# A change to a kernel

A Trainium2 kernel in Tile. Each change is traced through the code before it is run; then its result is given, and at the end why.

## The inputs

From the reference program:

~~~python
D_MODEL = 1024
BATCH = 1
SEQ = 1024
DEPTH = 1
GLA_HEADS = 4
GLA_DK = 64
GLA_DV = 128
GLA_RANK = 16
GLA_GATE_TEMP = 16.0
GLA_CHUNK = 64
GLA_WIDTH = GLA_HEADS * GLA_DV
DIFF_HEADS = 4
DIFF_DH = 64
DIFF_DV = 2 * DIFF_DH
DIFF_WIDTH = DIFF_HEADS * DIFF_DV
Q_BLOCK = 128
MIX_WIDTH = GLA_WIDTH + DIFF_WIDTH
REL_BUCKETS = 32
REL_MAX_DIST = 128
D_FF = 2816
CONV_WIDTH = 3
N_MOD = 6
EPS = 1e-6
IN_SIZES = (
    GLA_HEADS * GLA_DK,
    GLA_HEADS * GLA_DK,
    GLA_WIDTH,
    GLA_WIDTH,
    GLA_RANK,
    GLA_RANK,
    DIFF_HEADS * 2 * DIFF_DH,
    DIFF_HEADS * 2 * DIFF_DH,
    DIFF_WIDTH,
)
IN_TOTAL = sum(IN_SIZES)
kernel_name = "hymba_gla_diffattn_convffn_encoder"
_first_inputs = setup_inputs
_narrow_inputs = setup_inputs
~~~

The reference program's inputs, by name, type and shape:

~~~text
x: float32 [1, 1024, 1024]
c: float32 [1, 1024]
positions: int32 [1, 1024]
w_ada: float32 [1, 1024, 6144]
b_ada: float32 [1, 6144]
attn_norm_w: float32 [1, 1024]
w_in: float32 [1, 1024, 3104]
gla_dec_w_fwd: float32 [1, 16, 256]
gla_dec_b_fwd: float32 [1, 256]
gla_dec_w_bwd: float32 [1, 16, 256]
gla_dec_b_bwd: float32 [1, 256]
gla_norm_w: float32 [1, 512]
diff_lambda_q1: float32 [1, 64]
diff_lambda_k1: float32 [1, 64]
diff_lambda_q2: float32 [1, 64]
diff_lambda_k2: float32 [1, 64]
diff_norm_w: float32 [1, 128]
rel_bias_table: float32 [32, 4]
w_out: float32 [1, 1024, 1024]
ffn_norm_w: float32 [1, 1024]
w_up: float32 [1, 1024, 5632]
conv_w: float32 [1, 3, 5632]
conv_b: float32 [1, 5632]
w_down: float32 [1, 2816, 1024]
final_norm_w: float32 [1024]
~~~

## The kernel

This version passes the check below. Parts that the changes do not touch are left out, as marked.

~~~python
from contextlib import ExitStack
import concourse.bass as bass
import concourse.tile as tile
from concourse import mybir
from concourse.masks import make_identity
from concourse._compat import with_exitstack
F32 = mybir.dt.float32
F32R = mybir.dt.float32r
I32 = mybir.dt.int32
AF = mybir.ActivationFunctionType
ALU = mybir.AluOpType
AX = mybir.AxisListType
PSUM = bass.MemoryType.PSUM
P = 128
L = 1024
D = 1024
KT = D // P
NTT = L // P
TH = 512
GH = 4
DK = 64
DV = 128
RANK = 16
CH = 64
NCH = L // CH
DH_HEADS = 4
BUCKETS = 32
DFF = 2816
NFT = DFF // P
EPS = 1e-6
LAM_INIT = 0.2
INV_SQRT = 0.125
TEMP = 16.0
OFF_QG, OFF_KG, OFF_VG, OFF_RG = 0, 256, 512, 1024
OFF_LRF = 1536
OFF_QD, OFF_KD, OFF_VD = 1568, 2080, 2592
NREL = 2 * L - 1
PITCH = 2 * L
FAST_HEAD = P * (PITCH + 1) + PITCH
GEN0 = DH_HEADS * FAST_HEAD
GEN_BLK = P * PITCH
SK_SIZE = GEN0 + DH_HEADS * NTT * GEN_BLK
STARTS = [-(1 << 24), -90, -63, -45, -31, -22, -15, -11, -7, -6, -5, -4, -3, -2, -1, 0,
          1, 2, 3, 4, 5, 6, 7, 8, 12, 16, 23, 32, 46, 64, 91]
BUCKET_AT = [15, 14, 13, 12, 11, 10, 9, 8, 7, 6, 5, 4, 3, 2, 1, 0,
             17, 18, 19, 20, 21, 22, 23, 24, 25, 26, 27, 28, 29, 30, 31]
def run_all(gen):
    for _ in gen:
        pass
class Filler:
    def __init__(self, gens):
        self.gens = list(gens)
    def step(self, n=1):
        while n > 0 and self.gens:
            try:
                next(self.gens[0])
                n -= 1
            except StopIteration:
                self.gens.pop(0)
    def drain(self):
        while self.gens:
            self.step()
@with_exitstack
def hymba_kernel(ctx, tc, ins, bounds, out):
    nc = tc.nc
    V, S, G, T = nc.vector, nc.scalar, nc.gpsimd, nc.tensor
# ... lines 67 to 72 left out
    cp = ctx.enter_context(tc.tile_pool(name="cp", bufs=1))
    sp = ctx.enter_context(tc.tile_pool(name="sp", bufs=2))
    pp = ctx.enter_context(tc.tile_pool(name="pp", bufs=1, space=PSUM))
    heap = {}
    def open_heap(key, name, n, side, reuse="tile"):
        cm = tc.tile_pool(name=name, bufs=1, side=side, reuse_waits=reuse)
        heap[key] = (cm.__enter__(), n, cm)
    def close_heap(key):
        heap.pop(key)[2].__exit__(None, None, None)
    sk_t = tc.dram_tile([SK_SIZE], F32, name="sk")
    o_d = tc.dram_tile([2, 2, 2 * GH, P, TH], F32, name="o_d")
    lr_d = tc.dram_tile([64, L], F32, name="lr_d")
    gqk_d = tc.dram_tile([2, 2, P, L], F32, name="gqk_d")
    g2_d = tc.dram_tile([GH, 2, P, L], F32, name="g2_d")
    v_d = tc.dram_tile([GH, P, NTT, P], F32, name="v_d")
    r_d = tc.dram_tile([GH, P, L], F32, name="r_d")
    qk_d = tc.dram_tile([DH_HEADS, 2, 2, P, L], F32, name="qk_d")
    N_A, N_B, NRAW, NW = 20, 16, 2, 6
    open_heap("a", "heap_a", N_A, "left")
    open_heap("b", "heap_b", N_B, "right")
    def big(name, dt=F32, shape=None, key="a"):
        pool, n, _ = heap[key]
        return pool.tile(shape or [P, L], dt, name=name, tag="big_" + key, bufs=n)
    def half(name, dt=F32, shape=None, tag="half"):
        return sp.tile(shape or [P, TH], dt, name=name, tag=tag, bufs=5 if tag == "half" else 4)
    def raw_tile(name, shape=None):
        return sp.tile(shape or [P, 4, 256], F32, name=f"raw_{name}", tag="raw", bufs=NRAW)
    def w_tile(name, which, shape):
        return sp.tile(shape, F32R, name=f"w{which}_{name}", tag=f"w{which}", bufs=NW)
    def mm_ps(name, shape=None, tag="mm"):
        return pp.tile(shape or [P, TH], F32, name=name, tag=tag, bufs=2 if tag == "mm" else 1)
    def s_ps(name):
        return pp.tile([P, L], F32, name=name, tag="S", bufs=2)
    def small(name, n=1, bufs=4):
        return sp.tile([P, n], F32, name=name, tag=name.rstrip("0123456789_"), bufs=bufs)
    tsl = lambda i: slice(i * TH, (i + 1) * TH)
    psl = lambda i: slice(i * P, (i + 1) * P)
    F, B = slice(0, DK), slice(DK, P)
    ident = cp.tile([P, P], F32, name="ident")
    make_identity(nc, ident)
    ones = cp.tile([P, P], F32, name="ones")
    G.memset(ones, 1.0)
    inv_dv = cp.tile([P, P], F32, name="inv_dv")
    G.memset(inv_dv, 1.0 / DV)
    eps_c = cp.tile([P, 1], F32, name="eps_c")
    G.memset(eps_c, EPS)
    one_c = cp.tile([P, 1], F32, name="one_c")
    G.memset(one_c, 1.0)
    NPOS = 93
    pos_a = cp.tile([NPOS, 11], I32, name="pos_a")
    pos_b = cp.tile([NPOS, 11], I32, name="pos_b")
# ... lines 124 to 126 left out
    rows1 = cp.tile([81, P], F32, name="rows1")
    vec = lambda ap: ap.rearrange("(n p) -> n p", p=P)
    S.dma_start(out=rows1[0:8], in_=vec(ins["c"][0]))
    S.dma_start(out=rows1[8:16], in_=vec(ins["attn_norm_w"][0]))
    S.dma_start(out=rows1[16:24], in_=vec(ins["ffn_norm_w"][0]))
    S.dma_start(out=rows1[24:72], in_=vec(ins["b_ada"][0]))
    xt = [None] * NTT
    def load_x(t):
        xt[t] = big(f"x{t}")
        nc.sync.dma_start(out=xt[t], in_=x[psl(t), :])
    def load_ada(part, jj, tile_of):
        t = []
        for q in range(2):
            w = tile_of(f"wada{part}_{jj}_{q}")
            nc.sync.dma_start(
                out=w,
                in_=w_ada[tsl(q), part * D + jj * 256: part * D + (jj + 1) * 256]
                .rearrange("(k p) n -> p k n", p=P))
            t.append(w)
        return t
# ... lines 147 to 152 left out
    S.dma_start(out=rows1[72:76], in_=vec(ins["gla_norm_w"][0]))
    S.dma_start(out=rows1[76:77], in_=vec(ins["diff_norm_w"][0]))
    S.dma_start(out=rows1[77:81, 0:DK], in_=ins["gla_dec_b_fwd"][0].rearrange("(h d) -> h d", d=DK))
    S.dma_start(out=rows1[77:81, DK:P], in_=ins["gla_dec_b_bwd"][0].rearrange("(h d) -> h d", d=DK))
    hi_lo = []
    for nm, src in (("a", pos_a), ("b", pos_b)):
        part_i = cp.tile([NPOS, 11], I32, name=f"part_i{nm}")
        hi_f = cp.tile([NPOS, 11], F32, name=f"hi_f{nm}")
        lo_f = cp.tile([NPOS, 11], F32, name=f"lo_f{nm}")
        V.tensor_scalar(out=part_i, in0=src, scalar1=16, scalar2=None, op0=ALU.arith_shift_right)
        V.tensor_copy(out=hi_f, in_=part_i)
        V.tensor_scalar(out=part_i, in0=src, scalar1=65535, scalar2=None, op0=ALU.bitwise_and)
        V.tensor_copy(out=lo_f, in_=part_i)
        hi_lo.append((hi_f, lo_f))
    dpos = cp.tile([NPOS, 11], F32, name="dpos")
    dlo = cp.tile([NPOS, 11], F32, name="dlo")
    V.tensor_tensor(out=dpos, in0=hi_lo[1][0], in1=hi_lo[0][0], op=ALU.subtract)
    V.tensor_tensor(out=dlo, in0=hi_lo[1][1], in1=hi_lo[0][1], op=ALU.subtract)
    V.scalar_tensor_tensor(out=dpos, in0=dpos, scalar=65536.0, in1=dlo, op0=ALU.mult, op1=ALU.add)
    V.tensor_scalar(out=dlo, in0=dpos, scalar1=1.0, scalar2=None, op0=ALU.not_equal)
    nmis = cp.tile([NPOS, 1], F32, name="nmis")
    V.tensor_reduce(out=nmis, in_=dlo, axis=AX.X, op=ALU.max)
    mis_ps = mm_ps("mis_ps")
    T.matmul(mis_ps[0:1, 0:1], nmis, ones[0:NPOS, 0:1], start=True, stop=True)
    flag_f = cp.tile([1, 1], F32, name="flag_f")
    V.tensor_scalar(out=flag_f, in0=mis_ps[0:1, 0:1], scalar1=0.5, scalar2=None, op0=ALU.is_gt)
    flag_i = cp.tile([1, 1], I32, name="flag_i")
    V.tensor_copy(out=flag_i, in_=flag_f)
# ... lines 181 to 186 left out
    cols = cp.tile([P, 81], F32, name="cols")
    cps = mm_ps("cols_ps")
    T.transpose(cps[:, 0:81], rows1, ident[0:81, 0:81])
    V.tensor_copy(out=cols, in_=cps[:, 0:81])
    attn_w, ffn_w, b_ada = cols[:, 8:16], cols[:, 16:24], cols[:, 24:72]
    gla_w, diff_w, dec_b = cols[:, 72:76], cols[:, 76:77], cols[:, 77:81]
    silc = cp.tile([P, 8], F32, name="silc")
    S.activation(silc, cols[:, 0:8], AF.Exp, scale=-1.0)
    V.tensor_scalar(out=silc, in0=silc, scalar1=1.0, scalar2=None, op0=ALU.add)
    V.reciprocal(out=silc, in_=silc)
    V.tensor_tensor(out=silc, in0=silc, in1=cols[:, 0:8], op=ALU.mult)
    modc = cp.tile([P, 48], F32, name="modc")
    a_at = cp.tile([P, KT], F32, name="a_at")
    a_ff = cp.tile([P, KT], F32, name="a_ff")
    sh_at, sh_ff = modc[:, 0:8], modc[:, 24:32]
    def ada_cols(part, jj, tiles, on_pe):
        ps = mm_ps(f"ada_ps{part}_{jj}", tag="at" if on_pe or part == 0 else "mm")
        if on_pe:
            for b in range(2):
                for k in range(KT):
                    T.matmul(ps[:, b:b + 1], tiles[k // 4][:, k % 4, psl(b)], silc[:, k:k + 1],
                             start=(k == 0), stop=(k == KT - 1))
        else:
            acc = sp.tile([P, 256], F32, name=f"acc{part}_{jj}", tag="acc", bufs=2)
            for k in range(KT):
                w = tiles[k // 4][:, k % 4, :]
                if k == 0:
                    V.tensor_scalar(out=acc, in0=w, scalar1=silc[:, 0:1], scalar2=None, op0=ALU.mult)
                else:
                    V.scalar_tensor_tensor(out=acc, in0=w, scalar=silc[:, k:k + 1], in1=acc,
                                           op0=ALU.mult, op1=ALU.add)
            for b in range(2):
                T.matmul(ps[:, b:b + 1], acc[:, psl(b)], ones[:, 0:1], start=True, stop=True)
        c0 = part * 8 + 2 * jj
        V.tensor_tensor(out=modc[:, c0:c0 + 2], in0=ps[:, 0:2], in1=b_ada[:, c0:c0 + 2], op=ALU.add)
    def gen_ada(parts):
        for part in parts:
            for jj in range(4):
                ada_cols(part, jj, load_ada(part, jj, raw_tile), False)
                yield
    def gate_row(part, name):
        row = big(name)
        for j in range(KT):
            ps = mm_ps(f"{name}_ps{j}")
            c = part * 8 + j
            T.matmul(ps[:, 0:P], modc[:, c:c + 1].to_broadcast([P, P]), ident, start=True, stop=True)
            S.copy(out=row[:, psl(j)], in_=ps[:, 0:P])
        return row
    def rstd_of(src, name):
        junk = big(f"junk_{name}")
        ss = small(f"ss_{name}")
        S.activation(junk, src, AF.Square, accum_out=ss)
        lv = small(f"lv_{name}")
        S.activation(lv, ss, AF.Ln, scale=1.0 / D, bias=eps_c)
        rs = small(f"rs_{name}")
        S.activation(rs, lv, AF.Exp, scale=-0.5)
        return rs, junk
    def split(dst_hi, dst_lo, src, lo_eng):
        S.copy(out=dst_hi, in_=src)
        lo_eng.tensor_tensor(out=dst_lo, in0=src, in1=dst_hi.bitcast(F32), op=ALU.subtract)
    def xn_tile(src, name):
        rs, junk = rstd_of(src, name)
        V.tensor_scalar(out=junk, in0=src, scalar1=rs, scalar2=None, op0=ALU.mult)
        return junk
    def mod_T(xn4, j, th, a_col, sh_col, hi, lo, name, lo_eng, tag):
        ps = mm_ps(f"{name}_ps{j}_{th}", tag=tag)
        for i in range(4):
            T.transpose(ps[:, psl(i)], xn4[i][:, psl(j)], ident)
        hf = half(f"{name}_hf{j}_{th}")
        V.tensor_scalar(out=hf, in0=ps, scalar1=a_col[:, j:j + 1], scalar2=sh_col[:, j:j + 1],
                        op0=ALU.mult, op1=ALU.add)
        split(hi, lo, hf, lo_eng)
    def w_chunks(pieces, name, row=None):
        raw = raw_tile(name)
        for off, ap in pieces:
            nc.sync.dma_start(out=raw[:, :, off:off + ap.shape[2]], in_=ap)
        n = max(off + ap.shape[2] for off, ap in pieces)
        res = []
        for c in range(2):
            hi = w_tile(f"{name}_{c}", "hi", [P, 2, 256])
            lo = w_tile(f"{name}_{c}", "lo", [P, 2, 256])
            split(hi[:, :, 0:n], lo[:, :, 0:n], raw[:, 2 * c:2 * c + 2, 0:n], G)
            res.append((hi, lo))
        return res
    def w_rows(ap, row, name, mul_eng):
        raw = raw_tile(name, [P, 2, TH])
        nc.sync.dma_start(out=raw, in_=ap)
        res = []
        for i in range(2):
            hi = w_tile(f"{name}_{i}", "hi", [P, TH])
            lo = w_tile(f"{name}_{i}", "lo", [P, TH])
            mul_eng.tensor_tensor(out=raw[:, i, :], in0=raw[:, i, :], in1=row, op=ALU.mult)
            split(hi, lo, raw[:, i, :], G)
            res.append((hi, lo))
        return res
    def w_in_half(ranges, q, name):
        return w_chunks([(o, w_in[tsl(q), c0:c0 + n].rearrange("(k p) n -> p k n", p=P))
                         for o, c0, n in ranges], f"{name}_{q}")
    def w_in_unit(ranges, name):
        return w_in_half(ranges, 0, name) + w_in_half(ranges, 1, name)
    def wk(chunks, k):
        hi, lo = chunks[k // 2]
        return hi[:, k % 2, :], lo[:, k % 2, :]
    h_hi, h_lo = [None] * KT, [None] * KT
    def mm3(ps, wh, wl, rh, rl, first, last):
        T.matmul(ps, wh, rh, start=first, stop=False)
        T.matmul(ps, wh, rl, start=False, stop=False)
        T.matmul(ps, wl, rh, start=False, stop=last)
    def proj_T(chunks, m, th, name):
        ps = mm_ps(name)
        for k in range(KT):
            hi, lo = wk(chunks, k)
            mm3(ps, hi[:, psl(m)], lo[:, psl(m)], h_hi[k][:, tsl(th)], h_lo[k][:, tsl(th)],
                k == 0, k == KT - 1)
        return ps
    def proj_nat(chunks, tt, name):
        ps = mm_ps(name, [P, TH])
        for k in range(KT):
            hi, lo = wk(chunks, k)
            mm3(ps[:, 0:256], h_hi[k][:, psl(tt)], h_lo[k][:, psl(tt)], hi, lo, k == 0, k == KT - 1)
        return ps
    GQK = lambda pr: [(0, OFF_QG + pr * P, P), (P, OFF_KG + pr * P, P)]
    xn = [xn_tile(xt[t], f"xa{t}") for t in range(4)]
    for t in range(4, NTT):
        load_x(t)
    wl = big("wlr", F32R, [P, KT, 64])
    raw_lr = raw_tile("lr", [P, KT, 32])
    nc.sync.dma_start(out=raw_lr, in_=w_in[:, OFF_LRF:OFF_LRF + 32].rearrange("(k p) n -> p k n", p=P))
    split(wl[:, :, 0:32], wl[:, :, 32:64], raw_lr, V)
    g0 = []
    g0_ps = [s_ps(f"gqk0_ps{m}") for m in range(2)]
    lr_ps = [mm_ps(f"lr_ps{th}") for th in range(2)]
    for jj in range(4):
        if jj > 0:
            ada_tiles[(1, jj)] = load_ada(1, jj, ada_tile)
            ada_tiles[(0, jj)] = load_ada(0, jj, ada_tile)
        if jj % 2 == 0:
            g0 += w_in_half(GQK(0), jj // 2, "gqk0")
        ada_cols(1, jj, ada_tiles[(1, jj)], True)
        ada_cols(0, jj, ada_tiles[(0, jj)], False)
        js = slice(2 * jj, 2 * jj + 2)
        V.scalar_tensor_tensor(out=a_at[:, js], in0=modc[:, 8 + 2 * jj:10 + 2 * jj], scalar=1.0,
                               in1=attn_w[:, js], op0=ALU.add, op1=ALU.mult)
        if jj == 0:
            xn += [xn_tile(xt[t], f"xa{t}") for t in range(4, NTT)]
        for j in (2 * jj, 2 * jj + 1):
            h_hi[j], h_lo[j] = big(f"h_hi{j}", F32R, key="b"), big(f"h_lo{j}", F32R, key="b")
            for th in range(2):
                mod_T(xn[4 * th:4 * th + 4], j, th, a_at, sh_at, h_hi[j][:, tsl(th)], h_lo[j][:, tsl(th)], "h", G, "at" if th else "o")
            hi, lo = wk(g0, j)
            for th in range(2):
                for m in range(2):
                    mm3(g0_ps[m][:, tsl(th)], hi[:, psl(m)], lo[:, psl(m)], h_hi[j][:, tsl(th)],
                        h_lo[j][:, tsl(th)], j == 0, j == KT - 1)
                T.matmul(lr_ps[th][0:64], wl[:, j, :], h_hi[j][:, tsl(th)], start=(j == 0), stop=False)
                T.matmul(lr_ps[th][0:64], wl[:, j, :], h_lo[j][:, tsl(th)], start=False, stop=(j == KT - 1))
    def evac_gqk(ps, pr, which, th):
        o = half(f"gqk{pr}_{which}_{th}")
        S.activation(o, ps, AF.Copy, scale=INV_SQRT if which == 0 else 1.0)
        nc.sync.dma_start(out=gqk_d[which, pr, :, tsl(th)], in_=o)
    for th in range(2):
        o = half(f"lr{th}")
        S.copy(out=o[0:64], in_=lr_ps[th][0:64])
        nc.sync.dma_start(out=lr_d[:, tsl(th)], in_=o[0:64])
    for m in range(2):
        for th in range(2):
            evac_gqk(g0_ps[m][:, tsl(th)], 0, m, th)
    def bias_tables():
        tabr = cp.tile([2 * BUCKETS, DH_HEADS], F32, name="tabr")
        S.dma_start(out=tabr[0:BUCKETS], in_=tab_in)
        S.dma_start(out=tabr[BUCKETS:2 * BUCKETS], in_=tab_in)
        bnd = cp.tile([2 * BUCKETS, 2], F32, name="bnd")
        S.dma_start(out=bnd, in_=bounds)
        tabs = half("tabs", F32R, [P, DH_HEADS, P])[0:2 * BUCKETS]
        V.tensor_scalar(out=tabr, in0=tabr, scalar1=-1.0, scalar2=None, op0=ALU.mult)
        S.copy(out=tabs, in_=tabr.unsqueeze(2).to_broadcast([2 * BUCKETS, DH_HEADS, P]))
        lo_sl = slice(BUCKETS, 2 * BUCKETS)
        V.tensor_tensor(out=tabs[lo_sl],
                        in0=tabr[lo_sl].unsqueeze(2).to_broadcast([BUCKETS, DH_HEADS, P]),
                        in1=tabs[lo_sl].bitcast(F32), op=ALU.subtract)
        oh = []
        for c in range(2):
            io = big(f"io{c}", I32)
            G.iota(io[0:64], pattern=[[1, L]], base=c * L - (L - 1), channel_multiplier=0)
            fo = big(f"fo{c}")
            V.tensor_copy(out=fo[0:64], in_=io[0:64])
            ge = big(f"ge{c}")
            V.tensor_scalar(out=ge[0:64], in0=fo[0:64], scalar1=bnd[:, 0:1], scalar2=None, op0=ALU.is_ge)
            o = big(f"oh{c}", F32R)
            V.scalar_tensor_tensor(out=o[0:64], in0=fo[0:64], scalar=bnd[:, 1:2], in1=ge[0:64],
                                   op0=ALU.is_lt, op1=ALU.mult)
            oh.append(o)
        for h in range(DH_HEADS):
            for c in range(2):
                tb = big(f"tb{h}_{c}")
                ps = s_ps(f"tb_ps{h}_{c}")
                for n in range(2):
                    T.matmul(ps[:, tsl(n)], tabs[:, h, :], oh[c][0:64, tsl(n)], start=True, stop=True)
                S.copy(out=tb, in_=ps)
                w = L if c == 0 else L - 1
                base = h * FAST_HEAD + c * L
                dst = sk_t[base:base + P * (PITCH + 1)].rearrange("(p r) -> p r", r=PITCH + 1)[:, 0:w]
                nc.sync.dma_start(out=dst, in_=tb[:, 0:w])
    def load_bias(h, qb):
        t = big(f"bias{h}_{qb}")
        f_off = h * FAST_HEAD + (L - 1) - P * qb
        g_off = GEN0 + (h * NTT + qb) * GEN_BLK
        off = nc.s_assert_within(f_off + gen * (g_off - f_off), 0, SK_SIZE - GEN_BLK,
                                 skip_runtime_bounds_check_because="both offsets are constants of the shapes")
        src = sk_t[bass.ds(off, GEN_BLK)].rearrange("(p r) -> p r", r=PITCH)[:, 0:L]
        nc.sync.dma_start(out=t, in_=src)
        return t
    lam_r = cp.tile([1, 4, DK], F32, name="lam_r")
    for i, nm in enumerate(("diff_lambda_q1", "diff_lambda_k1", "diff_lambda_q2", "diff_lambda_k2")):
        S.dma_start(out=lam_r[:, i, :], in_=ins[nm])
    lam_p = cp.tile([1, 2, DK], F32, name="lam_p")
    V.tensor_tensor(out=lam_p, in0=lam_r[:, 0::2, :], in1=lam_r[:, 1::2, :], op=ALU.mult)
    lam_s = cp.tile([1, 2], F32, name="lam_s")
    V.tensor_reduce(out=lam_s, in_=lam_p, axis=AX.X, op=ALU.add)
    S.activation(lam_s, lam_s, AF.Exp)
    lam_v = cp.tile([1, 1], F32, name="lam_v")
    V.scalar_tensor_tensor(out=lam_v, in0=lam_s[:, 0:1], scalar=LAM_INIT, in1=lam_s[:, 1:2],
                           op0=ALU.add, op1=ALU.subtract)
    lam_ps = mm_ps("lam_ps")
    T.matmul(lam_ps[:, 0:1], ones[0:1, :], lam_v, start=True, stop=True)
    nlam = cp.tile([P, 1], F32, name="nlam")
    V.tensor_scalar(out=nlam, in0=lam_ps[:, 0:1], scalar1=-1.0, scalar2=None, op0=ALU.mult)
    dw08 = cp.tile([P, 1], F32, name="dw08")
    V.tensor_scalar(out=dw08, in0=diff_w, scalar1=1.0 - LAM_INIT, scalar2=None, op0=ALU.mult)
    vd = {}
    qk = {}
    def gen_vd(pr):
        ch = w_in_unit([(0, OFF_VD + pr * 256, 256)], f"vd{pr}")
        yield
        tiles = []
        for g in range(2):
            hi = big(f"vd_hi{pr}_{g}", F32R, [P, 4, 256])
            lo = big(f"vd_lo{pr}_{g}", F32R, [P, 4, 256])
            tiles.append((hi, lo))
        vd[pr] = tiles
        for tt in range(NTT):
            ps = proj_nat(ch, tt, f"vd_ps{pr}_{tt}")
            hi, lo = tiles[tt // 4]
            S.copy(out=hi[:, tt % 4, :], in_=ps[:, 0:256])
            V.tensor_tensor(out=lo[:, tt % 4, :], in0=ps[:, 0:256], in1=hi[:, tt % 4, :].bitcast(F32),
                            op=ALU.subtract)
            if tt % 2 == 1:
                yield
    def gen_qk(h):
        ch = w_in_unit([(0, OFF_QD + h * P, P), (P, OFF_KD + h * P, P)], f"qk{h}")
        yield
        for which in range(2):
            for th in range(2):
                ps = proj_T(ch, which, th, f"qk_ps{h}_{which}_{th}")
                hi = half(f"qk_hi{h}_{which}_{th}", F32R)
                lo = half(f"qk_lo{h}_{which}_{th}", F32R)
                if which == 0:
                    S.activation(hi, ps, AF.Copy, scale=-INV_SQRT)
                    V.scalar_tensor_tensor(out=lo, in0=ps, scalar=-INV_SQRT, in1=hi.bitcast(F32),
                                           op0=ALU.mult, op1=ALU.subtract)
                else:
                    S.copy(out=hi, in_=ps)
                    V.tensor_tensor(out=lo, in0=ps, in1=hi.bitcast(F32), op=ALU.subtract)
                nc.sync.dma_start(out=qk_d[h, which, 0, :, tsl(th)], in_=hi.bitcast(F32))
                nc.sync.dma_start(out=qk_d[h, which, 1, :, tsl(th)], in_=lo.bitcast(F32))
                yield
    def load_qk(h):
        qs = [big(f"qs{h}_{m}", F32R) for m in range(2)]
        k1 = [big(f"k1{h}_{m}", F32R) for m in range(2)]
        k2 = [big(f"k2{h}_{m}", F32R) for m in range(2)]
        for m in range(2):
            ms = slice(m * DK, (m + 1) * DK)
            for t, which, swap in ((qs[m], 0, 0), (k1[m], 1, 0), (k2[m], 1, 1)):
                for p in range(2):
                    nc.sync.dma_start(out=t[p * DK:(p + 1) * DK].bitcast(F32), in_=qk_d[h, which, p ^ swap, ms, :])
        qk[h] = (qs, k1, k2)
    def gen_gqk(pr):
        ch = w_in_unit(GQK(pr), f"gqk{pr}")
        yield
        for which in range(2):
            for th in range(2):
                evac_gqk(proj_T(ch, which, th, f"gqk_ps{pr}_{which}_{th}"), pr, which, th)
                yield
    def gen_gv(pr):
        ch = w_in_unit([(0, OFF_VG + pr * 256, 256)], f"gv{pr}")
        yield
        for t2 in range(NTT // 2):
            o = half(f"gv{pr}_{t2}", shape=[P, 2, 256])
            for i in range(2):
                ps = proj_nat(ch, 2 * t2 + i, f"gv_ps{pr}_{t2}_{i}")
                S.copy(out=o[:, i, :], in_=ps[:, 0:256])
            for i in range(2):
                nc.sync.dma_start(out=v_d[2 * pr + i, :, 2 * t2:2 * t2 + 2, :], in_=o[:, :, psl(i)])
            yield
    def gen_gr(pr):
        ch = w_in_unit([(0, OFF_RG + pr * 256, 256)], f"gr{pr}")
        yield
        for i in range(2):
            for th in range(2):
                ps = proj_T(ch, i, th, f"gr_ps{pr}_{i}_{th}")
                r = half(f"gr{pr}_{i}_{th}")
                S.activation(r, ps, AF.Exp, scale=-1.0)
                V.tensor_scalar(out=r, in0=r, scalar1=1.0, scalar2=None, op0=ALU.add)
                V.reciprocal(out=r, in_=r)
                V.tensor_tensor(out=r, in0=r, in1=ps, op=ALU.mult)
                nc.sync.dma_start(out=r_d[2 * pr + i, :, tsl(th)], in_=r)
                yield
    def head_norm(o_ps, w_col, k, th, r_t, name, htag, ptag):
        sq = half(f"sq_{name}", tag=htag)
        S.activation(sq, o_ps, AF.Square)
        ms = mm_ps(f"ms_{name}", tag=ptag)
        T.matmul(ms, inv_dv, sq, start=True, stop=True)
        rs = half(f"rsn_{name}", tag=htag)
        S.activation(rs, ms, AF.Ln, bias=eps_c)
        S.activation(rs, rs, AF.Exp, scale=-0.5)
        V.scalar_tensor_tensor(out=rs, in0=o_ps, scalar=w_col, in1=rs, op0=ALU.mult, op1=ALU.mult)
        if r_t is not None:
            G.tensor_tensor(out=rs, in0=rs, in1=r_t, op=ALU.mult)
        hi = half(f"ohi_{name}", F32R, tag=htag)
        lo = half(f"olo_{name}", F32R, tag=htag)
        split(hi, lo, rs, G)
        nc.sync.dma_start(out=o_d[th, 0, k], in_=hi.bitcast(F32))
        nc.sync.dma_start(out=o_d[th, 1, k], in_=lo.bitcast(F32))
# ... lines 510 to 512 left out
    def att_probs(h, qb):
        qs, k1, k2 = qk[h]
        bias = load_bias(h, qb)
        pr, zs = [], []
        for m in range(2):
            s = s_ps(f"s{h}_{qb}_{m}")
            for n in range(2):
                T.matmul(s[:, tsl(n)], qs[m][:, psl(qb)], k1[m][:, tsl(n)], start=True, stop=False)
                T.matmul(s[:, tsl(n)], qs[m][:, psl(qb)], k2[m][:, tsl(n)], start=False, stop=True)
            t = big(f"p{h}_{qb}_{m}")
            mx = small(f"mx_{h}_{qb}_{m}", bufs=6)
            V.tensor_tensor_reduce(out=t, in0=s, in1=bias, scale=1.0, scalar=3.0e38,
                                   op0=ALU.add, op1=ALU.min, accum_out=mx)
            z = small(f"z_{h}_{qb}_{m}", bufs=8)
            S.activation(t, t, AF.Exp, scale=-1.0, bias=mx, accum_out=z)
            pr.append(t)
            zs.append(z)
        pend_p[(h, qb)] = (pr, zs)
    def att_T(h, qb):
        pr, zs = pend_p.pop((h, qb))
        r0 = small(f"ra_{h}_{qb}")
        r1 = small(f"rb_{h}_{qb}")
        V.reciprocal(out=r1, in_=zs[1])
        V.tensor_tensor(out=r1, in0=r1, in1=nlam, op=ALU.mult)
        S.activation(pr[1], pr[1], AF.Copy, scale=r1)
        V.reciprocal(out=r0, in_=zs[0])
        a = pr[0]
        V.scalar_tensor_tensor(out=a, in0=a, scalar=r0, in1=pr[1], op0=ALU.mult, op1=ALU.add)
        if qb % 2 == 0:
            aT_of[(h, qb // 2)] = [(big(f"aTh{h}_{qb}_{g}", F32R, [P, 4, 256]),
                                    big(f"aTl{h}_{qb}_{g}", F32R, [P, 4, 256])) for g in range(2)]
        aT = aT_of[(h, qb // 2)]
        hsl = psl(qb % 2)
        for g in range(2):
            ps = mm_ps(f"aT_ps{h}_{qb}_{g}", [P, 4, P], "at")
            for i in range(4):
                T.transpose(ps[:, i, :], a[:, psl(4 * g + i)], ident)
            hi, lo = aT[g]
            S.copy(out=hi[:, :, hsl], in_=ps)
            V.tensor_tensor(out=lo[:, :, hsl], in0=ps, in1=hi[:, :, hsl].bitcast(F32), op=ALU.subtract)
    def att_out(h, u):
        vt = vd[h // 2]
        hs = psl(h % 2)
        th = u // 2
        if u % 2 == 0:
            o_of[(h, th)] = mm_ps(f"o{h}_{th}", tag="o")
        o_ps = o_of[(h, th)]
        us = slice((u % 2) * 256, (u % 2 + 1) * 256)
        aT = aT_of.pop((h, u))
        for k in range(KT):
            vh, vl = vt[k // 4]
            ah, al = aT[k // 4]
            mm3(o_ps[:, us], vh[:, k % 4, hs], vl[:, k % 4, hs], ah[:, k % 4, :], al[:, k % 4, :],
                k == 0, k == KT - 1)
        if u % 2 == 1:
            head_norm(o_ps, dw08, GH + h, th, None, f"d{h}_{th}", "ahalf", "at")
    dc_all = cp.tile([P, GH, NCH], F32, name="dc_all")
    def gla_decay_consts():
        dec = half("dec", F32, [P, GH, P])[0:64]
        G.memset(dec, 0.0)
        for r in range(2):
            for i, nm in enumerate(("gla_dec_w_fwd", "gla_dec_w_bwd")):
                nc.sync.dma_start(
                    out=dec[32 * r + 16 * i:32 * r + 16 * (i + 1), :, i * DK:(i + 1) * DK],
                    in_=ins[nm][0].rearrange("r (h d) -> r h d", d=DK))
        rmask = big("rmask", F32, [P, NCH, CH])
        G.memset(rmask, 1.0)
        G.memset(rmask[F, :, 0:1], 0.0)
        G.memset(rmask[B, :, CH - 1:CH], 0.0)
        lr = big("lrT")[0:64]
        nc.sync.dma_start(out=lr, in_=lr_d)
        return dec, rmask.rearrange("p n c -> p (n c)"), lr
    def gen_gla_pre(h, gdc):
        dec, rm, lr = gdc
        pr, hh = h // 2, h % 2
        z = s_ps(f"gz{h}")
        for n in range(2):
            T.matmul(z[:, tsl(n)], dec[:, h, :], lr[:, tsl(n)], start=True, stop=True)
        ab = big(f"gab{h}")
        la = big(f"gla{h}")
        S.activation(ab, z, AF.Abs, bias=dec_b[:, h:h + 1])
        S.activation(ab, ab, AF.Exp, scale=-1.0)
        S.activation(ab, ab, AF.Ln, bias=one_c)
        V.tensor_scalar(out=la, in0=z, scalar1=dec_b[:, h:h + 1], scalar2=0.0, op0=ALU.add, op1=ALU.min)
        G.tensor_tensor(out=la, in0=la, in1=ab, op=ALU.subtract)
        yield
        V.tensor_tensor_scan(out=ab[F], data0=rm[F], data1=la[F], initial=0.0, op0=ALU.mult, op1=ALU.add)
        V.tensor_tensor_scan(out=ab[B, ::-1], data0=rm[B, ::-1], data1=la[B, ::-1], initial=0.0,
                             op0=ALU.mult, op1=ALU.add)
        S.activation(la, ab, AF.Exp, scale=1.0 / TEMP)
        S.activation(ab, ab, AF.Exp, scale=-1.0 / TEMP)
        eqv = la.rearrange("p (n c) -> p n c", c=CH)
        V.tensor_copy(out=dc_all[F, h, :], in_=eqv[F, :, CH - 1])
        V.tensor_copy(out=dc_all[B, h, :], in_=eqv[B, :, 0])
        yield
        for i, e in enumerate((la, ab)):
            t = big(f"gqk_s{h}_{i}")
            for b in range(2):
                nc.sync.dma_start(out=t[b * DK:(b + 1) * DK], in_=gqk_d[i, pr, hh * DK:(hh + 1) * DK, :])
            G.tensor_tensor(out=t, in0=t, in1=e, op=ALU.mult)
            nc.sync.dma_start(out=g2_d[h, i], in_=t)
            yield
    def gla_mask_consts():
        mtmp = half("mtmp")
        mf_f, mb_f = mtmp[:, 0:P], mtmp[:, P:2 * P]
        G.memset(mtmp, 1.0)
        G.affine_select(out=mf_f, in_=mf_f, pattern=[[1, P]], base=0, channel_multiplier=-1,
                        compare_op=ALU.is_ge, fill=0.0)
        G.memset(mf_f[F, DK:P], 0.0)
        G.affine_select(out=mb_f, in_=mb_f, pattern=[[-1, P]], base=-1, channel_multiplier=1,
                        compare_op=ALU.is_ge, fill=0.0)
        G.memset(mb_f[B, 0:DK], 0.0)
        mf = cp.tile([P, P], I32, name="mf")
        mb = cp.tile([P, P], I32, name="mb")
        V.tensor_copy(out=mf, in_=mf_f)
        V.tensor_copy(out=mb, in_=mb_f)
        att2 = cp.tile([P, 4, P], F32, name="att2")
        G.memset(att2, 0.0)
        return mf, mb, att2
    def gen_gla(h, gmc):
        mf, mb, att2 = gmc
        q2, k2 = big(f"gq{h}", key="g"), big(f"gk{h}", key="g")
        nc.sync.dma_start(out=k2, in_=g2_d[h, 1])
        vt = big(f"gv{h}", F32, [P, NTT, P], "g")
        nc.sync.dma_start(out=vt, in_=v_d[h])
        nc.sync.dma_start(out=q2, in_=g2_d[h, 0])
        dc = dc_all[:, h, :]
        us = [big(f"gu{h}_{g}", shape=[P, 8, P], key="g") for g in range(2)]
        for g in range(2):
            kn = half(f"kn{h}_{g}", shape=[P, 4, P])
            kps = mm_ps(f"kn_ps{h}_{g}", [P, 4, P])
            for i in range(4):
                T.transpose(kps[:, i, :], k2[:, psl(4 * g + i)], ident)
            S.copy(out=kn, in_=kps)
            for e in range(2):
                ups = mm_ps(f"u_ps{h}_{g}_{e}", [P, 4, P])
                es = slice(e * DK, (e + 1) * DK)
                for i in range(4):
                    T.matmul(ups[:, i, :], kn[es, i, :], vt[es, 4 * g + i, :], start=True, stop=True)
                V.tensor_tensor(out=us[g][:, e::2, :], in0=ups,
                                in1=dc[:, 8 * g + e:8 * g + 8:2].unsqueeze(2).to_broadcast([P, 4, P]),
                                op=ALU.mult)
            yield
        st = [big(f"gs{h}_{g}", shape=[P, 8, P], key="g") for g in range(2)]
        G.memset(st[0][F, 0, :], 0.0)
        G.memset(st[1][B, 7, :], 0.0)
        sl = lambda ar, n, r: ar[n // 8][r, n % 8, :]
        for n in range(NCH - 1):
            V.scalar_tensor_tensor(out=sl(st, n + 1, F), in0=sl(st, n, F), scalar=dc[F, n:n + 1],
                                   in1=sl(us, n, F), op0=ALU.mult, op1=ALU.add)
            m = NCH - 1 - n
            V.scalar_tensor_tensor(out=sl(st, m - 1, B), in0=sl(st, m, B), scalar=dc[B, m:m + 1],
                                   in1=sl(us, m, B), op0=ALU.mult, op1=ALU.add)
            if n in (4, 9):
                yield
        yield
        r_t = big(f"gr{h}", key="g")
        nc.sync.dma_start(out=r_t, in_=r_d[h])
        for th in range(2):
            pf = mm_ps(f"pf{h}_{th}", [P, 4, P])
            pb = mm_ps(f"pb{h}_{th}", [P, 4, P])
            for i in range(4):
                cs = psl(4 * th + i)
                T.matmul(pf[:, i, :], k2[F, cs], q2[F, cs], start=True, stop=True)
                T.matmul(pb[:, i, :], k2[B, cs], q2[B, cs], start=True, stop=True)
            at = att2
            V.copy_predicated(at, mf.unsqueeze(1).to_broadcast([P, 4, P]), pf)
            V.copy_predicated(at, mb.unsqueeze(1).to_broadcast([P, 4, P]), pb)
            o_ps = mm_ps(f"go{h}_{th}")
            for i in range(4):
                tt = 4 * th + i
                T.matmul(o_ps[:, psl(i)], vt[:, tt, :], at[:, i, :], start=True, stop=False)
                for e in range(2):
                    n = 2 * tt + e
                    T.matmul(o_ps[:, i * P + e * CH:i * P + (e + 1) * CH], st[n // 8][:, n % 8, :],
                             q2[:, n * CH:(n + 1) * CH], start=False, stop=(e == 1))
            head_norm(o_ps, gla_w[:, h:h + 1], h, th, r_t[:, tsl(th)], f"g{h}_{th}", "half", "mm")
            yield
    bias_tables()
    gdc = gla_decay_consts()
    pre = Filler([gen_gla_pre(h, gdc) for h in range(GH)])
    first = Filler([gen_gqk(1), gen_qk(0), gen_vd(0)])
    while first.gens:
        first.step(1)
        pre.step(1)
    pre.drain()
    gmc = gla_mask_consts()
    seq = [(h, qb) for h in range(DH_HEADS) for qb in range(NTT)]
    proj = {0: [gen_qk(1), gen_gv(0), gen_gr(0)], 1: [gen_vd(1), gen_qk(2), gen_qk(3), gen_gv(1), gen_gr(1)]}
    ada = Filler([gen_ada([2, 4, 3, 5])])
    gla = Filler([gen_gla(h, gmc) for h in range(GH)])
    fl = None
    load_qk(0)
    for i in range(len(seq) + 1):
        if i < len(seq):
            h, qb = seq[i]
            if qb == 0 and h > 0:
                if fl is not None:
                    fl.drain()
                    ada.step(2)
                if h == 2:
                    close_heap("b")
                    open_heap("g", "heap_g", N_B, "right")
                load_qk(h)
            att_probs(h, qb)
        if i > 0:
            h, qb = seq[i - 1]
            if qb == 0:
                fl = Filler(proj.get(h, []))
            att_T(h, qb)
            if h < 2:
                fl.step(2 if h == 0 else 3)
                if qb % 2 == 0:
                    ada.step(2)
            else:
                gla.step(2)
            if qb % 2 == 1:
                att_out(h, qb // 2)
    ada.drain()
    gla.drain()
    close_heap("g")
    close_heap("a")
    open_heap("a", "heap_c", N_A + N_B, "left")
    V.scalar_tensor_tensor(out=a_ff, in0=modc[:, 32:40], scalar=1.0, in1=ffn_w, op0=ALU.add, op1=ALU.mult)
    g_a = gate_row(2, "g_a")
    cw = cp.tile([P, 176], F32, name="cw")
    rr = ins["conv_w"][0].rearrange("t (f p) -> (t f) p", p=P)
    cb = ins["conv_b"][0].rearrange("(f p) -> f p", p=P)
    for i in range(2):
        rows2 = half(f"rows2_{i}")[0:88, 0:P]
        if i == 0:
            S.dma_start(out=rows2, in_=rr[0:88])
        else:
            S.dma_start(out=rows2[0:44], in_=rr[88:132])
            S.dma_start(out=rows2[44:88], in_=cb)
        ps = mm_ps(f"cw_ps{i}")
        T.transpose(ps[:, 0:88], rows2, ident[0:88, 0:88])
        V.tensor_copy(out=cw[:, 88 * i:88 * (i + 1)], in_=ps[:, 0:88])
    x1 = []
    h2 = {}
    for th in range(2):
        oT = {}
        for hp2 in range(GH):
            for c in range(2):
                t = big(f"oT{th}_{hp2}_{c}", F32R, [P, 2, TH])
                nc.sync.dma_start(out=t.bitcast(F32), in_=o_d[th, c, 2 * hp2:2 * hp2 + 2].rearrange("k p n -> p k n"))
                oT[(hp2, c)] = t
        for t in range(4 * th, 4 * th + 4):
            xx = big(f"x1_{t}")
            nc.sync.dma_start(out=xx, in_=x[psl(t), :])
            x1.append(xx)
        xn4 = []
        for d in range(2):
# ... lines 766 to 794 left out
        us = [s_ps(f"u{f}_{b}") for b in range(2)]
        for th, b in ((0, 0), (0, 1), (1, 0), (1, 1)) if f == 0 else ((0, 0), (1, 0), (0, 1), (1, 1)):
# ... lines 797 to 801 left out
        tt = []
# ... lines 803 to 813 left out
        V.tensor_tensor(out=tt[0], in0=tt[0], in1=tt[1], op=ALU.mult)
# ... lines 815 to 851 left out
def general_bias(tc, big, cp, posr, tab_in, sk_t):
    nc = tc.nc
    V = nc.vector
    pk = big("gb_pk", I32)
    nc.sync.dma_start(out=pk, in_=posr.to_broadcast([P, L]))
    pq = cp.tile([P, NTT], I32, name="gb_pq")
    nc.sync.dma_start(out=pq, in_=posr[0].rearrange("(n p) -> p n", p=P))
    tabb = cp.tile([P, BUCKETS, DH_HEADS], F32, name="gb_tab")
    nc.sync.dma_start(out=tabb, in_=tab_in.rearrange("b h -> (b h)").unsqueeze(0).to_broadcast([P, BUCKETS * DH_HEADS])
                      .rearrange("p (b h) -> p b h", h=DH_HEADS))
    V.tensor_scalar(out=tabb, in0=tabb, scalar1=-1.0, scalar2=None, op0=ALU.mult)
    def parts(src, i, hf, lf):
        V.tensor_scalar(out=i, in0=src, scalar1=16, scalar2=None, op0=ALU.arith_shift_right)
        V.tensor_copy(out=hf, in_=i)
        V.tensor_scalar(out=i, in0=src, scalar1=65535, scalar2=None, op0=ALU.bitwise_and)
        V.tensor_copy(out=lf, in_=i)
    kh, kl, lo, hi, w = [big(f"gb_{n}") for n in ("kh", "kl", "lo", "hi", "w")]
    bs = [big(f"gb_b{h}") for h in range(DH_HEADS)]
    parts(pk, lo.bitcast(I32), kh, kl)
    qi = cp.tile([P, NTT], I32, name="gb_qi")
    qh = cp.tile([P, NTT], F32, name="gb_qh")
    ql = cp.tile([P, NTT], F32, name="gb_ql")
    parts(pq, qi, qh, ql)
    for qb in range(NTT):
        V.tensor_scalar(out=lo, in0=kl, scalar1=ql[:, qb:qb + 1], scalar2=None, op0=ALU.subtract)
        V.tensor_scalar(out=hi, in0=kh, scalar1=qh[:, qb:qb + 1], scalar2=None, op0=ALU.subtract)
        V.tensor_scalar(out=w, in0=lo, scalar1=0.0, scalar2=None, op0=ALU.is_lt)
        V.scalar_tensor_tensor(out=lo, in0=w, scalar=65536.0, in1=lo, op0=ALU.mult, op1=ALU.add)
        V.tensor_tensor(out=hi, in0=hi, in1=w, op=ALU.subtract)
        V.tensor_scalar(out=w, in0=hi, scalar1=32767.5, scalar2=None, op0=ALU.is_gt)
        V.scalar_tensor_tensor(out=hi, in0=w, scalar=-65536.0, in1=hi, op0=ALU.mult, op1=ALU.add)
        V.tensor_scalar(out=w, in0=hi, scalar1=-32768.5, scalar2=None, op0=ALU.is_lt)
        V.scalar_tensor_tensor(out=hi, in0=w, scalar=65536.0, in1=hi, op0=ALU.mult, op1=ALU.add)
        V.scalar_tensor_tensor(out=hi, in0=hi, scalar=65536.0, in1=lo, op0=ALU.mult, op1=ALU.add)
# ... lines 886 to 896 left out
_INS = ["x", "c", "positions", "w_ada", "b_ada", "attn_norm_w", "w_in", "gla_dec_w_fwd", "gla_dec_b_fwd",
# ... lines 898 to 900 left out
def bucket_bounds():
    import numpy as np
    b = np.zeros((2 * BUCKETS, 2), np.float32)
    b[:, 0] = 1e9
    b[:, 1] = 1e9
    for i, (s, k) in enumerate(zip(STARTS, BUCKET_AT)):
        e = STARTS[i + 1] if i + 1 < len(STARTS) else 1 << 24
        for r in (0, BUCKETS):
            b[r + k] = (s - 0.5, e - 0.5)
    return b
def kernel(**inputs):
# ... lines 912 to 917 left out
    for name in _INS:
        a = _np.ascontiguousarray(inputs[name])
        arrays[f"in_{name}_dram"] = a
        aps[name] = nc.dram_tensor(f"in_{name}_dram", a.shape, _mybir.dt.from_np(a.dtype), kind="ExternalInput").ap()
    bnd = bucket_bounds()
    arrays["in_bounds_dram"] = bnd
    b_ap = nc.dram_tensor("in_bounds_dram", bnd.shape, _mybir.dt.from_np(bnd.dtype), kind="ExternalInput").ap()
    o_ap = nc.dram_tensor("out_0_dram", (1, L, D), F32, kind="ExternalOutput").ap()
# ... lines 926 to 930 left out
~~~

## The check

Each version is built for the chip and then run in the instruction-level simulator with its race detector on. The run must end, and the outputs must be finite and agree with the reference within bounds. A version can fail by a data race, a semaphore race, a deadlock, NaN or inf, wrong values, a read of memory that it has not written, or a refusal by the build. The simulator fills memory that was never written with NaN and refuses most reads of bytes that still belong to an earlier tile. Tile gives a tile its slot at its first write; tiles of one tag take their slots in the order in which the code first writes them, while other ready work may be reordered; a deadlock over slots is found when the kernel is built.

## Change 1, to the kernel above

~~~diff
--- before.py
+++ after.py
@@ -86,6 +86,7 @@
     g2_d = tc.dram_tile([GH, 2, P, L], F32, name="g2_d")
     v_d = tc.dram_tile([GH, P, NTT, P], F32, name="v_d")
     r_d = tc.dram_tile([GH, P, L], F32, name="r_d")
+    vd_d = tc.dram_tile([2, 2, P, NTT, 256], F32, name="vd_d")
     qk_d = tc.dram_tile([DH_HEADS, 2, 2, P, L], F32, name="qk_d")
     N_A, N_B, NRAW, NW = 20, 16, 2, 6
     open_heap("a", "heap_a", N_A, "left")
@@ -232,8 +233,9 @@
             T.matmul(ps[:, 0:P], modc[:, c:c + 1].to_broadcast([P, P]), ident, start=True, stop=True)
             S.copy(out=row[:, psl(j)], in_=ps[:, 0:P])
         return row
-    def rstd_of(src, name):
-        junk = big(f"junk_{name}")
+    def rstd_of(src, name, junk=None):
+        if junk is None:
+            junk = big(f"junk_{name}")
         ss = small(f"ss_{name}")
         S.activation(junk, src, AF.Square, accum_out=ss)
         lv = small(f"lv_{name}")
@@ -306,33 +308,40 @@
             mm3(ps[:, 0:256], h_hi[k][:, psl(tt)], h_lo[k][:, psl(tt)], hi, lo, k == 0, k == KT - 1)
         return ps
     GQK = lambda pr: [(0, OFF_QG + pr * P, P), (P, OFF_KG + pr * P, P)]
-    xn = [xn_tile(xt[t], f"xa{t}") for t in range(4)]
-    for t in range(4, NTT):
-        load_x(t)
+    def xn_in_place(t):
+        junk = half(f"sqx{t}").bitcast(mybir.dt.bfloat16)
+        rs, _ = rstd_of(xt[t], f"xa{t}", junk)
+        V.tensor_scalar(out=xt[t], in0=xt[t], scalar1=rs, scalar2=None, op0=ALU.mult)
+    for t in range(4):
+        xn_in_place(t)
     wl = big("wlr", F32R, [P, KT, 64])
     raw_lr = raw_tile("lr", [P, KT, 32])
     nc.sync.dma_start(out=raw_lr, in_=w_in[:, OFF_LRF:OFF_LRF + 32].rearrange("(k p) n -> p k n", p=P))
     split(wl[:, :, 0:32], wl[:, :, 32:64], raw_lr, V)
     g0 = []
+    g0 += w_in_half(GQK(0), 0, "gqk0")
+    for t in range(4, NTT):
+        load_x(t)
     g0_ps = [s_ps(f"gqk0_ps{m}") for m in range(2)]
     lr_ps = [mm_ps(f"lr_ps{th}") for th in range(2)]
     for jj in range(4):
         if jj > 0:
             ada_tiles[(1, jj)] = load_ada(1, jj, ada_tile)
             ada_tiles[(0, jj)] = load_ada(0, jj, ada_tile)
-        if jj % 2 == 0:
-            g0 += w_in_half(GQK(0), jj // 2, "gqk0")
+        if jj == 1:
+            g0 += w_in_half(GQK(0), 1, "gqk0")
         ada_cols(1, jj, ada_tiles[(1, jj)], True)
         ada_cols(0, jj, ada_tiles[(0, jj)], False)
         js = slice(2 * jj, 2 * jj + 2)
         V.scalar_tensor_tensor(out=a_at[:, js], in0=modc[:, 8 + 2 * jj:10 + 2 * jj], scalar=1.0,
                                in1=attn_w[:, js], op0=ALU.add, op1=ALU.mult)
         if jj == 0:
-            xn += [xn_tile(xt[t], f"xa{t}") for t in range(4, NTT)]
+            for t in range(4, NTT):
+                xn_in_place(t)
         for j in (2 * jj, 2 * jj + 1):
             h_hi[j], h_lo[j] = big(f"h_hi{j}", F32R, key="b"), big(f"h_lo{j}", F32R, key="b")
             for th in range(2):
-                mod_T(xn[4 * th:4 * th + 4], j, th, a_at, sh_at, h_hi[j][:, tsl(th)], h_lo[j][:, tsl(th)], "h", G, "at" if th else "o")
+                mod_T(xt[4 * th:4 * th + 4], j, th, a_at, sh_at, h_hi[j][:, tsl(th)], h_lo[j][:, tsl(th)], "h", G, "at" if th else "o")
             hi, lo = wk(g0, j)
             for th in range(2):
                 for m in range(2):
@@ -418,20 +427,26 @@
     def gen_vd(pr):
         ch = w_in_unit([(0, OFF_VD + pr * 256, 256)], f"vd{pr}")
         yield
+        for t2 in range(NTT // 2):
+            hi = half(f"vd_hi{pr}_{t2}", F32R, [P, 2, 256])
+            lo = half(f"vd_lo{pr}_{t2}", F32R, [P, 2, 256])
+            for i in range(2):
+                ps = proj_nat(ch, 2 * t2 + i, f"vd_ps{pr}_{t2}_{i}")
+                S.copy(out=hi[:, i, :], in_=ps[:, 0:256])
+                V.tensor_tensor(out=lo[:, i, :], in0=ps[:, 0:256], in1=hi[:, i, :].bitcast(F32), op=ALU.subtract)
+            nc.sync.dma_start(out=vd_d[pr, 0, :, 2 * t2:2 * t2 + 2, :], in_=hi.bitcast(F32))
+            nc.sync.dma_start(out=vd_d[pr, 1, :, 2 * t2:2 * t2 + 2, :], in_=lo.bitcast(F32))
+            yield
+    def load_vd(pr):
         tiles = []
         for g in range(2):
-            hi = big(f"vd_hi{pr}_{g}", F32R, [P, 4, 256])
-            lo = big(f"vd_lo{pr}_{g}", F32R, [P, 4, 256])
-            tiles.append((hi, lo))
+            ab = []
+            for c in range(2):
+                t = big(f"vd{pr}_{g}_{c}", F32R, [P, 4, 256])
+                nc.sync.dma_start(out=t.bitcast(F32), in_=vd_d[pr, c, :, 4 * g:4 * g + 4, :])
+                ab.append(t)
+            tiles.append(tuple(ab))
         vd[pr] = tiles
-        for tt in range(NTT):
-            ps = proj_nat(ch, tt, f"vd_ps{pr}_{tt}")
-            hi, lo = tiles[tt // 4]
-            S.copy(out=hi[:, tt % 4, :], in_=ps[:, 0:256])
-            V.tensor_tensor(out=lo[:, tt % 4, :], in0=ps[:, 0:256], in1=hi[:, tt % 4, :].bitcast(F32),
-                            op=ALU.subtract)
-            if tt % 2 == 1:
-                yield
     def gen_qk(h):
         ch = w_in_unit([(0, OFF_QD + h * P, P), (P, OFF_KD + h * P, P)], f"qk{h}")
         yield
@@ -528,7 +543,7 @@
             pr.append(t)
             zs.append(z)
         pend_p[(h, qb)] = (pr, zs)
-    def att_T(h, qb):
+    def att_T(h, qb, on_pool):
         pr, zs = pend_p.pop((h, qb))
         r0 = small(f"ra_{h}_{qb}")
         r1 = small(f"rb_{h}_{qb}")
@@ -537,7 +552,11 @@
         S.activation(pr[1], pr[1], AF.Copy, scale=r1)
         V.reciprocal(out=r0, in_=zs[0])
         a = pr[0]
-        V.scalar_tensor_tensor(out=a, in0=a, scalar=r0, in1=pr[1], op0=ALU.mult, op1=ALU.add)
+        if on_pool:
+            S.activation(a, a, AF.Copy, scale=r0)
+            G.tensor_tensor(out=a, in0=a, in1=pr[1], op=ALU.add)
+        else:
+            V.scalar_tensor_tensor(out=a, in0=a, scalar=r0, in1=pr[1], op0=ALU.mult, op1=ALU.add)
         if qb % 2 == 0:
             aT_of[(h, qb // 2)] = [(big(f"aTh{h}_{qb}_{g}", F32R, [P, 4, 256]),
                                     big(f"aTl{h}_{qb}_{g}", F32R, [P, 4, 256])) for g in range(2)]
@@ -629,15 +648,15 @@
         att2 = cp.tile([P, 4, P], F32, name="att2")
         G.memset(att2, 0.0)
         return mf, mb, att2
-    def gen_gla(h, gmc):
+    def gen_gla(h, gmc, key):
         mf, mb, att2 = gmc
-        q2, k2 = big(f"gq{h}", key="g"), big(f"gk{h}", key="g")
+        q2, k2 = big(f"gq{h}", key=key), big(f"gk{h}", key=key)
         nc.sync.dma_start(out=k2, in_=g2_d[h, 1])
-        vt = big(f"gv{h}", F32, [P, NTT, P], "g")
+        vt = big(f"gv{h}", F32, [P, NTT, P], key)
         nc.sync.dma_start(out=vt, in_=v_d[h])
         nc.sync.dma_start(out=q2, in_=g2_d[h, 0])
         dc = dc_all[:, h, :]
-        us = [big(f"gu{h}_{g}", shape=[P, 8, P], key="g") for g in range(2)]
+        us = [big(f"gu{h}_{g}", shape=[P, 8, P], key=key) for g in range(2)]
         for g in range(2):
             kn = half(f"kn{h}_{g}", shape=[P, 4, P])
             kps = mm_ps(f"kn_ps{h}_{g}", [P, 4, P])
@@ -653,7 +672,7 @@
                                 in1=dc[:, 8 * g + e:8 * g + 8:2].unsqueeze(2).to_broadcast([P, 4, P]),
                                 op=ALU.mult)
             yield
-        st = [big(f"gs{h}_{g}", shape=[P, 8, P], key="g") for g in range(2)]
+        st = [big(f"gs{h}_{g}", shape=[P, 8, P], key=key) for g in range(2)]
         G.memset(st[0][F, 0, :], 0.0)
         G.memset(st[1][B, 7, :], 0.0)
         sl = lambda ar, n, r: ar[n // 8][r, n % 8, :]
@@ -666,7 +685,7 @@
             if n in (4, 9):
                 yield
         yield
-        r_t = big(f"gr{h}", key="g")
+        r_t = big(f"gr{h}", key=key)
         nc.sync.dma_start(out=r_t, in_=r_d[h])
         for th in range(2):
             pf = mm_ps(f"pf{h}_{th}", [P, 4, P])
@@ -690,26 +709,26 @@
             yield
     bias_tables()
     gdc = gla_decay_consts()
-    pre = Filler([gen_gla_pre(h, gdc) for h in range(GH)])
-    first = Filler([gen_gqk(1), gen_qk(0), gen_vd(0)])
-    while first.gens:
-        first.step(1)
-        pre.step(1)
-    pre.drain()
     gmc = gla_mask_consts()
+    ada = Filler([gen_ada([2, 4, 3, 5])])
+    proj = Filler([gen_gqk(1), gen_gv(0), gen_gr(0), gen_qk(0), gen_vd(0)])
+    side = Filler([gen_gla_pre(0, gdc), gen_gla_pre(1, gdc), gen_gla_pre(2, gdc), gen_gla_pre(3, gdc),
+                   gen_gla(0, gmc, "a"), gen_gla(1, gmc, "a")])
+    while proj.gens:
+        proj.step(1)
+        side.step(2)
+    side.drain()
+    proj_of = {0: [gen_qk(1), gen_gv(1), gen_gr(1)], 1: [gen_vd(1), gen_qk(2), gen_qk(3)]}
+    gla = Filler([gen_gla(2, gmc, "g"), gen_gla(3, gmc, "g")])
     seq = [(h, qb) for h in range(DH_HEADS) for qb in range(NTT)]
-    proj = {0: [gen_qk(1), gen_gv(0), gen_gr(0)], 1: [gen_vd(1), gen_qk(2), gen_qk(3), gen_gv(1), gen_gr(1)]}
-    ada = Filler([gen_ada([2, 4, 3, 5])])
-    gla = Filler([gen_gla(h, gmc) for h in range(GH)])
     fl = None
+    load_vd(0)
     load_qk(0)
     for i in range(len(seq) + 1):
         if i < len(seq):
             h, qb = seq[i]
             if qb == 0 and h > 0:
-                if fl is not None:
-                    fl.drain()
-                    ada.step(2)
+                fl.drain()
                 if h == 2:
                     close_heap("b")
                     open_heap("g", "heap_g", N_B, "right")
@@ -718,14 +737,15 @@
         if i > 0:
             h, qb = seq[i - 1]
             if qb == 0:
-                fl = Filler(proj.get(h, []))
-            att_T(h, qb)
+                if h == 2:
+                    load_vd(1)
+                fl = Filler(proj_of.get(h, []))
+            att_T(h, qb, h >= 2 and qb % 2 == 1)
             if h < 2:
-                fl.step(2 if h == 0 else 3)
-                if qb % 2 == 0:
-                    ada.step(2)
+                fl.step(2)
+                ada.step(1)
             else:
-                gla.step(2)
+                gla.step(1)
             if qb % 2 == 1:
                 att_out(h, qb // 2)
     ada.drain()
~~~

### Trace

**Step 1. Hunks in order.**
- New DRAM tile `vd_d`, [2,2,P,NTT,256].
- `rstd_of` takes an optional `junk`.
- `xn_in_place` normalises `xt[t]` in place. Its scratch is a `half` tile seen as bf16. `xn` goes.
- `g0` half 0 loads before the jj loop, half 1 at jj==1. `load_x(4..7)` moves later.
- `gen_vd` writes `vd_d` through `half` tiles. `load_vd` reads it into four `big_a` tiles.
- `att_T` gets a Pool branch.
- `gen_gla` takes a heap key.
- Schedule: `proj` [gqk1, gv0, gr0, qk0, vd0] steps by 1. `side` [four pre, gla0, gla1] steps by 2. Later fillers change.
- Main loop: `load_vd(1)` at h==2, smaller steps.

**Step 2. In-place x.** Does anything read raw `xt` after the scaling? The Square reads `xt[t]` first, the `tensor_scalar` then overwrites it elementwise, and `mod_T` transposes it. The later x1 stage reloads `x[psl(t), :]` from DRAM. Scratch: 512 fp32 = 2048 bytes = 1024 bf16, matching the [P,1024] source. Only `ss`, fp32, is consumed. Tiles 4..7 are loaded before the loop and scaled at jj==0 before `mod_T`. The values close.

**Step 3. `g0` chunks.** `wk(g0, j)` uses chunk j//2. At jj=0 it needs chunk 0, at jj=1 chunk 1, at jj=2 chunk 2, at jj=3 chunk 3. Half 0 supplies chunks 0 and 1, and half 1, appended at jj=1, supplies 2 and 3. Four tiles per tag fit NW=6. `ada_tile` is left out, so its tag is not judged.

**Step 4. `half` slots (5).** `dec` stays live until the z matmuls of pre head 3. `mtmp` is short-lived. `gen_vd` holds hi and lo, two beside `dec`. Heads of `gen_gla` come after the pre steps, and `head_norm` uses sq, rs, hi, lo, four in all. No `half` tile of these generators spans a yield. The count fits.

**Step 5. `big_a` slots (20).** In the side phase, `gen_gla` on "a" needs q2, k2, vt, two us, two st, r_t: 8. In attention: vd 4, qk 6, bias 1, p of two blocks 4, aT 4: 19. `load_vd(1)` is emitted after `att_out(1,3)`, the last reader of vd[0], and before `att_out(2,0)`. `load_qk(h)` follows the last `att_probs` of h-1. No slot cycle is found.

**Step 6. Pool branch.** `G.tensor_tensor(out=a, in0=a, in1=pr[1])` works on SBUF `big` tiles only, so the rule that GpSimd cannot touch PSUM is kept. `a*r0 + pr[1]` is the same value as before. Closed.

**Step 7. Yield counts for the new schedule.** Does each DRAM read in `side` follow its write in `proj`? `Filler.step` counts yields, and a StopIteration costs nothing. `gen_gqk(1)` has 1+4 yields: proj 1..5. `gen_gv(0)` has 1+4: proj 6..10, with t2 = 0,1,2,3 stored in 7,8,9,10. `gen_gr(0)`: proj 11..15, with `r_d[0]` halves in 12 and 13, `r_d[1]` in 14 and 15. Each pre head has 4 yields (la, scan, i=0, i=1): side 1..16. `gen_gla` has 2+2+1+2 = 7: gla0 is side 17..23, gla1 is 24..30. Iteration k runs proj k, then side 2k-1 and 2k.

**Step 8. Pre heads.** Pre head 2 reads `gqk_d[i, 1]` in side 11 and 12, iteration 6. The four evacuations ended in iteration 5. Closed.

**Step 9. `v_d` for head 0.** The first segment of gla0 is side 17, iteration 9, with `nc.sync.dma_start(out=vt, in_=v_d[h])`. It reads all 8 token tiles. By iteration 9, proj has done t2 = 0,1,2, hence tiles 0..5. The store `v_d[2 * pr + i, :, 2 * t2:2 * t2 + 2, :]` for t2=3 comes in iteration 10. Tiles 6 and 7 of `v_d[0]` have no writer in front of this read. Could the dependency tracker mend it? It orders by the traced program, so the later store becomes a write after the read, not its source. The fault stands.

**Step 10. `r_d` for head 0.** After side 21 the code resumes with `nc.sync.dma_start(out=r_t, in_=r_d[h])`, in side 22, iteration 11. Proj 11 is only the weight load of `gen_gr(0)`. The first `r_d` store of any head is proj 12. At this read the whole `r_d` tile has never been written.

**Step 11. Use of the bytes.** `vt[:, tt, :]` for tt=6,7 feeds the u products and the output matmuls. `r_t` multiplies every head-0 result in `head_norm` through `G.tensor_tensor(out=rs, in0=rs, in1=r_t, op=ALU.mult)`. The bytes are used.

**Step 12. Head 1.** gla1 starts at side 24, iteration 12, after `v_d[1]` is complete. Its `r_t` load is side 29, iteration 15; proj 15 has just stored the last half of `r_d[1]`. This closes with nothing spare. Heads 2 and 3 run after h==2, and `gen_gv(1)` and `gen_gr(1)` are drained before then.

**Step 13. Weighing.** The slot counts form no cycle, and the Pool operands are legal. The certain fault on every schedule is that head 0 of `gen_gla` is traced ahead of its producers: a quarter of `v_d[0]` and all of `r_d[0]`. The forecast is a read of DRAM memory never written. The competing label is NaN, since that is what such memory holds and it would spread to the output, but the unwritten read precedes it. A lesser risk is the builder's view of the bf16 scratch beside an accumulated sum.

Verdict before the run: it reads memory that it has not written, or goes out of bounds (chance of passing: 3 in 100).

### Result

The version produced NaN or inf.

~~~text
NonfiniteError: v_d_71 has 32768 nan elements, 25%
~~~

## Trying a fix

Step 9 found it. The `v_d[0]` read covers 128 x 8 x 128 = 131072 elements; its two unwritten token tiles are the message's 32768, or 25%. Step 10's `r_d[0]` is the same slip. One side yield per projection yield puts both loads behind their stores.

~~~diff
--- before.py
+++ after.py
@@ -717,5 +717,5 @@
     while proj.gens:
         proj.step(1)
-        side.step(2)
+        side.step(1)
     side.drain()
     proj_of = {0: [gen_qk(1), gen_gv(1), gen_gr(1)], 1: [gen_vd(1), gen_qk(2), gen_qk(3)]}
~~~

Head 0 now loads `v_d[0]` in iteration 17, after the stores end in 10, and `r_d[0]` in iteration 22, after 13. Head 1 starts in 24; `side.drain()` finishes it. `gqk_d` for pair 1 is complete in 5 and read from 11. `dec` now holds one of five `half` slots until iteration 13, leaving four where projections hold at most two. A hidden fault in the reduced-precision scratch or attention slots remains possible, but their counts close, so passing is likely. Chance of passing: 85 in 100.

The patched version passed the check.

The pass bears out that head 0 lacked its producers. With `side.step(1)` both loads follow their stores, which cures the fault; the patched version was not run on a chip. Given up is the pace of two: after 26 iterations the last four `gen_gla(1)` steps are left to `side.drain()`, with no projection between. The early `r_d[0]` load was never tested alone. Heads 2 and 3, loaded after `fl.drain()`, need no mending.

## Why change 1 failed

The deciding rule, from the code and the stated check, is that the stores of the bytes that a load takes from a DRAM tile must be traced before that load. In the first passing kernel `gen_gla` ran only in the `else` branch for h >= 2, after `fl.drain()` had finished `gen_gv` and `gen_gr`. A chip would be harmed: the load takes whatever bytes lie there, since the later store is at best ordered after it (not run).

The trace in hindsight. The forecast was right about the unwritten read; the result reports it as NaN. Steps 9 and 10 decide the case and hold. Step 13 says "the unwritten read precedes it"; in fact the first report is the NaN found in `v_d` itself, so the two were one event. Step 4 counts the `hi` and `lo` of `gen_vd` as "two beside `dec`", but the last read of `dec` is in side step 13, iteration 7 of the failing version, and `gen_vd(0)` begins at proj step 21; the overcount is harmless.

The `r_d[0]` fault of step 10 is real in the code, but the run stopped before it; the patched version does not have it. Step 3 left `ada_tile` unjudged for missing lines. The patched version retains the in-place x, bf16 scratch and Pool branch, settling those doubts for the simulator only.

To carry over. When generators that store to DRAM are interleaved with generators that load it back, count yields on both sides and check that each load is traced after the last store of the bytes that it reads, for every head and every buffer.
